# A change to a kernel

A Trainium2 kernel in Tile. Each change is traced through the code before it is run; then its result is given, and at the end why.

## The inputs

From the reference program:

~~~python
D_MODEL = 1024
BATCH = 1
SEQ = 512
DEPTH = 2
N_MIXERS = 2
DN_HEADS = 8
DN_HEAD_DIM = 128
DN_INNER = DN_HEADS * DN_HEAD_DIM
DN_CONV = 4
DN_CHUNK = 64
DN_IN_COLS = 4 * DN_INNER + 2 * DN_HEADS
CV_WIDTH = 31
MEM_LEN = 256
XA_HEADS = 4
XA_HEAD_DIM = D_MODEL // XA_HEADS
D_FF = 4 * D_MODEL
N_DN_LAYERS = (DEPTH + 1) // 2
N_CV_LAYERS = DEPTH // 2
RMS_EPS = 1e-6
LN_EPS = 1e-5
kernel_name = "hybrid_deltanet_conformer_xattn_trunk"
_drawn_inputs = setup_inputs
def setup_inputs(seed: int = 0) -> dict:
    key = jax.random.key(seed)
    ks = jax.random.split(key, 32)
    f32 = jnp.float32
    def nrm(k, shape, scale):
        return jax.random.normal(k, shape, f32) * scale
    def gain(k, shape):
        return 1.0 + 0.02 * jax.random.normal(k, shape, f32)
    dt = jax.random.uniform(ks[6], (N_DN_LAYERS, DN_HEADS), f32, 1e-3, 1e-1)
    return {
        "x": jax.random.normal(ks[0], (BATCH, SEQ, D_MODEL), f32),
        "mem": jax.random.normal(ks[1], (BATCH, MEM_LEN, D_MODEL), f32),
        "dn_norm": gain(ks[2], (N_DN_LAYERS, D_MODEL)),
        "dn_w_in": nrm(ks[3], (N_DN_LAYERS, D_MODEL, DN_IN_COLS), D_MODEL ** -0.5),
        "dn_w_conv": nrm(ks[4], (N_DN_LAYERS, DN_CONV, 3 * DN_INNER), DN_CONV ** -0.5),
        "dn_a_log": jnp.log(jax.random.uniform(ks[5], (N_DN_LAYERS, DN_HEADS), f32, 1.0, 16.0)),
        "dn_dt_bias": dt + jnp.log(-jnp.expm1(-dt)),
        "dn_out_norm": gain(ks[7], (N_DN_LAYERS, DN_HEAD_DIM)),
        "dn_w_out": nrm(ks[8], (N_DN_LAYERS, DN_INNER, D_MODEL), DN_INNER ** -0.5),
        "cv_norm": gain(ks[9], (N_CV_LAYERS, D_MODEL)),
        "cv_w_pw1": nrm(ks[10], (N_CV_LAYERS, D_MODEL, 2 * D_MODEL), D_MODEL ** -0.5),
        "cv_b_pw1": nrm(ks[11], (N_CV_LAYERS, 2 * D_MODEL), 0.02),
        "cv_w_dw": nrm(ks[12], (N_CV_LAYERS, CV_WIDTH, D_MODEL), CV_WIDTH ** -0.5),
        "cv_b_dw": nrm(ks[13], (N_CV_LAYERS, D_MODEL), 0.02),
        "cv_ln_g": gain(ks[14], (N_CV_LAYERS, D_MODEL)),
        "cv_ln_b": nrm(ks[15], (N_CV_LAYERS, D_MODEL), 0.02),
        "cv_w_pw2": nrm(ks[16], (N_CV_LAYERS, D_MODEL, D_MODEL), D_MODEL ** -0.5),
        "cv_b_pw2": nrm(ks[17], (N_CV_LAYERS, D_MODEL), 0.02),
        "xa_norm": gain(ks[18], (DEPTH, D_MODEL)),
        "xa_mem_norm": gain(ks[19], (DEPTH, D_MODEL)),
        "xa_w_q": nrm(ks[20], (DEPTH, D_MODEL, D_MODEL), D_MODEL ** -0.5),
        "xa_w_kv": nrm(ks[21], (DEPTH, D_MODEL, 2 * D_MODEL), D_MODEL ** -0.5),
        "xa_w_o": nrm(ks[22], (DEPTH, D_MODEL, D_MODEL), D_MODEL ** -0.5),
        "mlp_norm": gain(ks[23], (DEPTH, D_MODEL)),
        "mlp_w_up": nrm(ks[24], (DEPTH, D_MODEL, D_FF), D_MODEL ** -0.5),
        "mlp_w_down": nrm(ks[25], (DEPTH, D_FF, D_MODEL), D_FF ** -0.5),
        "final_norm": gain(ks[26], (D_MODEL,)),
    }
def setup_inputs(seed=0):
    import zlib
    import numpy as np
    out = dict(_drawn_inputs(seed))
    spreads = {}
    factors = {'dn_norm': 2.832,
     'dn_out_norm': 4.828,
     'cv_norm': 7.231,
     'cv_b_pw1': 7.209,
     'cv_b_dw': 3.95,
     'cv_ln_g': 6.89,
     'cv_ln_b': 7.95,
     'cv_b_pw2': 4.931,
     'xa_norm': 8.0,
     'xa_mem_norm': 8.0,
     'final_norm': 2.812}
    for name, (base, spread) in spreads.items():
        noise = np.random.default_rng([zlib.crc32(name.encode()), seed]).standard_normal(out[name].shape)
        drawn = base * np.exp(spread * noise) if base else spread * noise
        out[name] = __import__('jax').numpy.asarray(drawn.astype(out[name].dtype))
    for name, factor in factors.items():
        out[name] = (out[name] * factor).astype(out[name].dtype)
    return out
~~~

## The kernel

This version passes the check below. Parts that the changes do not touch are left out, as marked.

~~~python
from contextlib import ExitStack, nullcontext
import concourse.bass as bass
import concourse.tile as tile
from concourse import mybir
from concourse.masks import make_identity
from concourse._compat import with_exitstack
F32 = mybir.dt.float32
F32R = mybir.dt.float32r
AF = mybir.ActivationFunctionType
ALU = mybir.AluOpType
AX = mybir.AxisListType
P = 128
# ... lines 13 to 19 left out
OFF = {n: 8 * i for i, n in enumerate(_VECS)}
# ... lines 21 to 31 left out
def tile_trunk(ctx, tc, xT, memT, x_d, mem_d, prm_d, adt_d, bdw_d, tap_d, fin_d, w_ab, w_kq, w_v, w_z, w_dno, w_pw1, w_pw2,
               w_q, w_k, w_vv, w_o, w_up, w_dn, yT):
# ... lines 34 to 36 left out
    wp = ctx.enter_context(tc.tile_pool(name="wp", bufs=2))
    fsp = ctx.enter_context(tc.tile_pool(name="fsp", bufs=3))
# ... lines 39 to 42 left out
    def nm(s):
        cnt[0] += 1
        return f"{s}_{cnt[0]}"
    def slot(dt=F32, s="u", shape=(P, NT)):
        return up.tile(list(shape), dt, tag="u", name=nm(s))
    def psum(s="ps"):
        return psp.tile([P, NT], F32, tag="ps", name=nm(s))
    def small(n, s="sm"):
        return sp.tile([P, n], F32, tag="sm", name=nm(s))
    def const(shape, s, dt=F32):
        return cp.tile(list(shape), dt, tag=s, name=s)
    def tt(e, o, a, b, op):
        return e.tensor_tensor(out=o, in0=a, in1=b, op=op)
    def stt(o, a, s, b, op0, op1):
        return dve.scalar_tensor_tensor(out=o, in0=a, scalar=s, in1=b, op0=op0, op1=op1)
    def ts(e, o, a, s1, op0, s2=None, op1=None):
        if op1 is None:
# ... lines 60 to 80 left out
    raw0 = wp.tile([P, 1024], F32, tag="raw", name="raw0", bufs=RAWB)
# ... lines 82 to 97 left out
    tri_le = const([P, P], "tri_le")
    pool.affine_select(out=tri_le, in_=ones, pattern=[[1, P]], compare_op=ALU.is_ge, fill=0.0,
                       base=0, channel_multiplier=-1)
    tri_gt = const([P, P], "tri_gt")
    pool.affine_select(out=tri_gt, in_=ones, pattern=[[-1, P]], compare_op=ALU.is_gt, fill=0.0,
                       base=0, channel_multiplier=1)
    piece(act, 1)
    ones_r = const([P, P], "ones_r", F32R)
    pool.tensor_copy(ones_r, ones)
    tri_mid = const([P, P], "tri_mid")
    ts(pool, tri_mid, tri_le, tri_le[:, 63:64], ALU.subtract)
    ind = const([P, 4], "ind")
    headm = const([P, 8], "headm")
    eps_rms = const([P, 1], "eps_rms")
    pool.memset(eps_rms, EPS)
    eps_ln = const([P, 1], "eps_ln")
    pool.memset(eps_ln, LN_EPS)
# ... lines 115 to 121 stand in the diff
        for hf in range(n):
            put(key, hf)
    def plan_kv(layer, lo=0, hi=8):
        for i in range(lo, hi):
            if i < 4:
                plan(("K", layer, i), w_k[layer, i])
            else:
                plan(("V", layer, i - 4), w_vv[layer, i - 4])
    def plan_x(layer):
        for h in range(4):
            plan(("xq", layer, h), w_q[layer, h])
        for h in range(4):
            plan(("xo", layer, h), w_o[layer, h])
    def plan_mlp(layer):
        for kind, g in MLP_ORDER:
# ... lines 137 to 153 stand in the diff
            src = {"k": w_kq[gq * 4 + i], "q": w_kq[gq * 4 + 2 + i], "z": w_z[j], "v": w_v[j]}[kind]
            plan((kind, j), src)
    plan_kv(0)
    for i in range(4):
        plan(("do", i), w_dno[i])
    plan_x(0)
    plan_mlp(0)
    for i in range(8):
        srcs[("pw1", i)] = w_pw1[i]
        srcs[("K", 1, i) if i < 4 else ("V", 1, i - 4)] = w_k[1, i] if i < 4 else w_vv[1, i - 4]
    for kind, i in CONV_SEQ:
        if kind == "p":
            put(("pw1", i // 2), i % 2)
        elif kind == "k":
            put(("K", 1, i // 2) if i < 8 else ("V", 1, i // 2 - 4), i % 2)
    for i in range(4):
        plan(("pw2", i), w_pw2[i])
    plan_x(1)
    plan_mlp7(1)
    ws = {"next": 0, "split": 0, "load": 1, "raw": {0: raw0}, "hl": {}}
    def raw_tile(s="raw"):
        return wp.tile([P, 1024], F32, tag="raw", name=nm(s), bufs=RAWB)
    def wload():
# ... lines 177 to 183 stand in the diff
        ws["split"] += 1
# ... lines 185 to 191 stand in the diff
            ins = [act.copy(h, raw)]
        if u < 4:
            tc.keep_in_program_order(ins[0])
        gp = kind == "pw1" and 2 * i + hf > 6 or j and kind == "K" and i == 1 and hf == 0
        ins.append(tt(pool if gp else dve, lo, raw, h.bitcast(F32), ALU.subtract))
        if not gp:
            ws["ins"] = ins[1]
# ... lines 199 to 204 stand in the diff
        while ws["load"] <= need[min(i + NRAW + 1, len(order) - 1)]:
            wload()
        while ws["split"] < min(i + (NW if i > 2 else (1, 2, 2)[i]), len(order)):
            wsplit()
# ... lines 209 to 242 stand in the diff
        pe.matmul(ps, wh, xl, start=False, stop=False)
        pe.matmul(ps, wl, xh, start=False, stop=last)
    def wk(w, k):
        c = slice(k * P, (k + 1) * P)
        return w[0][:, c], w[1][:, c]
    def proj(w, xs, ps, k0=0, k1=KT, inside=None):
        for k in range(k0, k1):
            mm3(ps, wk(w, k), xs[k], k == 0, k == KT - 1)
            if inside and k in inside:
                inside[k]()
    def halves(key, hf, xs, reg, name, cut=4, inside=None):
        st = {}
        def first():
            st["w"] = wnext(key, hf)
            reg[name] = psum("h")
            proj(st["w"], xs, reg[name], 0, cut)
        return [first, lambda: proj(st["w"], xs, reg[name], cut, 8, inside)]
    def proj_moving(w, hf, q, xs, pss, cs_=None):
        for c, ps in enumerate(pss):
            if cs_ is not None and c not in cs_:
                continue
            cs = slice(c * P, (c + 1) * P)
            for kk in range(2):
                k = q * 4 + hf * 2 + kk
                xh, xl = xs[k]
                s = slice(kk * 512, (kk + 1) * 512)
                pe.matmul(ps, xh[:, cs], w[0][:, s], start=k == 0, stop=False)
                pe.matmul(ps, xh[:, cs], w[1][:, s], start=False, stop=False)
                pe.matmul(ps, xl[:, cs], w[0][:, s], start=False, stop=k == KT - 1)
    def split(src, s):
        h = slot(F32R, s + "h")
        act.copy(h, src)
        lo = slot(F32R, s + "l")
        tt(dve, lo, src, h.bitcast(F32), ALU.subtract)
        return h, lo
    urgent = []
    def run(mains, sides):
        last = max(int(k[0]) for k in sides) + 1
        for i in range(max(len(mains), last)):
            low = ws.get("ins")
            if i < len(mains):
                mains[i]()
            with ExitStack() as stack:
                if low is not None and i > FENCE:
# ... lines 287 to 301 left out
    class Norm:
        def __init__(self, gname):
            self.g, self.acc, self.xs, self.n = gname, None, [], 0
# ... lines 305 to 307 left out
        def parts(self, t, h, pin=lambda i: i):
            xh = slot(F32R, "xh")
            pin(act.activation(xh, h, AF.Copy, scale=pc(self.g, t)))
            xl = slot(F32R, "xl")
            pin(stt(xl, h, pc(self.g, t), xh.bitcast(F32), ALU.mult, ALU.subtract))
            self.xs.append((xh, xl))
        def square(self, h):
# ... lines 315 to 317 left out
            if self.acc is None:
                self.acc = sq
            else:
                tt(dve if self.n == KT else pool, self.acc, self.acc, sq, ALU.add)
            if self.n == KT:
                self.hl = split(self.acc, "sq")
# ... lines 324 to 336 left out
        def spread(self):
# ... lines 338 to 340 left out
            ws["rb"] = act.copy(self.rb, ps2)
            tc.keep_in_program_order(ws["rb"])
# ... lines 343 to 346 left out
    class DeltaNet:
        def __init__(self, norm):
# ... lines 349 to 356 left out
            self.DB, self.fs = {}, {}
            self.S = [None, None]
        def gates_in(self):
            self.ab = slot(s="ab")
            tc.keep_in_program_order(tt(dve, self.ab[0:32, :], self.ps.pop("ab")[0:32, :], self.n.rb[0:32, :], ALU.mult))
            dve.tensor_copy(self.tok, self.n.tok)
        def gates(self):
# ... lines 364 to 401 left out
            stt(spl, lg, -2.0, mx, ALU.mult, ALU.subtract)
# ... lines 403 to 419 left out
        def decay_sums(self):
# ... lines 421 to 423 left out
            act.copy(v, ps[:, 0:P])
            for a in (1, 3):
                rs = slice(32 * a, 32 * a + 32)
                tt(dve, v[rs], ps[rs, 0:P], v[rs].bitcast(F32), ALU.subtract)
# ... lines 428 to 431 left out
        def decay(self, hs):
# ... lines 433 to 438 left out
            for h in hs:
# ... lines 440 to 444 left out
                pool.affine_select(out=c4(dt), in_=c4(dt), pattern=[[0, 4], [1, P]], compare_op=ALU.is_ge, fill=0.0,
                                   base=0, channel_multiplier=-1)
                self.DtM[h] = dt
        def conv_raw(self, ps):
            raw = wp.tile([P, 542], F32, tag="cv", name=nm("cv"), bufs=NCV)
            pool.memset(raw[:, 0:3], 0.0)
            tt(dve, raw[:, 3:515], ps, self.n.rb, ALU.mult)
            return raw
        def conv_taps(self, raw, ti, npool):
            w = [pc("w_conv", ti * 4 + j) for j in range(4)]
            a = slot(s="cva")
            act.activation(a, raw[:, 0:512], AF.Copy, scale=w[0])
            for j in range(1, 4):
                if j <= npool:
                    b = slot(s="cvq")
                    act.activation(b, raw[:, j:j + 512], AF.Copy, scale=w[j])
                    tt(pool, a, a, b, ALU.add)
                else:
                    stt(a, raw[:, j:j + 512], w[j], a, ALU.mult, ALU.add)
            return a
        def silu(self, d, key, pin=False):
            ins = act.activation(d[key], d[key], AF.Silu)
            if pin:
                tc.keep_in_program_order(ins)
        def ev_k(self, h):
            self.M["k", h] = self.conv_raw(self.ps.pop(("k", h)))
        def tap_k(self, h):
            self.KT[h] = self.conv_taps(self.M.pop(("k", h)), 8 + h, CONV_K)
        def ev_q(self, h):
            self.M["q", h] = self.conv_raw(self.ps.pop(("q", h)))
        def tap_q(self, h):
            self.M["q", h] = self.conv_taps(self.M["q", h], h, CONV_Q)
        def k2(self, h):
            hc = slice(h * 4, h * 4 + 4)
# ... lines 479 to 484 left out
            for c in range(4):
                cs = slice(c * P, (c + 1) * P)
# ... lines 487 to 490 left out
            act.copy(kt, ps)
# ... lines 492 to 501 left out
        def q2(self, h):
            hc = slice(h * 4, h * 4 + 4)
            kT, qT = self.KT[h], self.M.pop(("q", h))
            ps = psum("ai")
            for c in range(4):
                cs = slice(c * P, (c + 1) * P)
                pe.matmul(ps[:, cs], kT[:, cs], qT[:, cs], start=True, stop=True)
            ai = self.DtM.pop(h)
# ... lines 510 to 512 left out
        def q3(self, h):
            ps, sq = psum("qt"), slot(s="sqq")
            for c in range(4):
                cs = slice(c * P, (c + 1) * P)
                pe.transpose(ps[:, cs], self.QT[h][:, cs], ident)
            for c in range(4):
                cs = slice(c * P, (c + 1) * P)
# ... lines 520 to 523 left out
        def fs_in(self, h):
            gq, bt, n = h // 4, c4(self.BT[h]), h % 4 * 4
            if gq not in self.DB:
                self.DB[gq] = fsp.tile([P, 1024], F32, tag="fs", name=nm("DB"))
                pool.memset(self.DB[gq], 0.0)
            db = self.DB[gq].rearrange("p (i n) -> p i n", n=32)
            for b in range(4):
                bs = slice(32 * b, 32 * b + 32)
                (dve.tensor_copy if gq else act.copy)(db[bs, :, n:n + 4], bt[bs, :, bs].rearrange("p c i -> p i c"))
        def fs_begin(self, gq):
            X = fsp.tile([P, 1024], F32, tag="fs", name=nm("X"))
            pool.memset(X, 0.0)
            pool.memset(X[:, 0:1024:33], 1.0)
            FT = fsp.tile([P, 1024], F32, tag="fs", name=nm("FT"))
            dve.transpose(out=FT, in_=self.DB.pop(gq))
            self.fs[gq] = FT, X
        def fs_steps(self, gq, j0, j1):
            B3, X3 = [t.rearrange("p (i j) -> p i j", j=32) for t in self.fs[gq]]
            for j in range(j0, min(j1, 31)):
                n, w = 31 - j, j + 1
                tmp = slot(s="fst")
                t3 = tmp[:, 0:n * w].rearrange("p (i j) -> p i j", j=w)
                tt(dve, t3, B3[:, w:32, j:w].to_broadcast([P, n, w]),
                   X3[:, j:w, 0:w].to_broadcast([P, n, w]), ALU.mult)
                tt(dve, X3[:, w:32, 0:w], X3[:, w:32, 0:w], t3, ALU.subtract)
        def fs_end(self, gq):
            t = fsp.tile([P, 1024], F32, tag="fs", name=nm("UB"))
            dve.transpose(out=t, in_=self.fs[gq][-1])
            self.fs[gq] = t.rearrange("p (i n) -> p n i", n=32)
        def mg_pre(self, h):
            u0, bt = slot(s="u0"), self.BT.pop(h)
            pool.memset(u0, 0.0)
            for b in range(4):
                bs = slice(32 * b, 32 * b + 32)
                pool.memset(c4(bt)[bs, :, bs], 0.0)
            self.M[h] = u0, bt
        def mg_a(self, h):
            (u0, bt), n = self.M[h], slice(h % 4 * 4, h % 4 * 4 + 4)
            for b in range(4):
                bs = slice(32 * b, 32 * b + 32)
                (act.copy if b % 2 else dve.tensor_copy)(c4(u0)[bs, :, bs], self.fs[h // 4][bs, n, :])
            x0 = slot(s="x0")
            dve.transpose(out=x0, in_=u0)
            self.M[h] = u0, x0, bt
        def mg_w(self, h):
            u0, x0, bt = self.M[h]
# ... lines 570 to 574 left out
            self.M[h] = u0, u0, w, 1
        def mg_y(self, h):
            u0, y, w, n = self.M[h]
            ps = psum("mg")
            r = 128 - 32 * n
            k = slice(0, 128 if n == 1 else r + 32)
            cs = slice(32 * n, 128)
            for c in range(4):
                pe.matmul(c4(ps)[0:r, c, cs], c4(w)[k, c, 0:r], c4(y)[k, c, cs], start=True, stop=True)
            if n < 3:
                y = slot(s="y")
                act.copy(c4(y)[0:r, :, 32 * n + 32:128], c4(ps)[0:r, :, 32 * n + 32:128])
            tt(dve, c4(u0)[0:r, :, cs], c4(u0)[0:r, :, cs], c4(ps)[0:r, :, cs], ALU.add)
            self.M[h] = u0, y, w, n + 1
        def mg_end(self, h):
            self.mg_y(h)
            self.U[h] = self.M.pop(h)[0]
        def ev_v(self, h):
            self.M["v", h] = self.conv_raw(self.ps.pop(("v", h)))
        def tap_v(self, h):
            self.VT[h] = self.conv_taps(self.M.pop(("v", h)), 16 + h, CONV_V[h])
        def norm_k(self, gq):
            hs = slice(16 * gq, 16 * gq + 16)
# ... lines 598 to 612 left out
        def mm_z(self, gq, u, half):
            q, hf = u // 2, u % 2
            if u == 0 and half == 0:
                self.ps["z"] = [psum("z") for _ in range(4)]
            if half == 0:
                self.M["wz"] = wnext(("z", gq * 2 + q), hf)
            proj_moving(self.M["wz"], hf, q, self.xs, self.ps["z"], (0, 1) if half == 0 else (2, 3))
# ... lines 620 to 624 left out
        def rec(self, gq, c, step):
            cs = slice(c * P, (c + 1) * P)
            hs = [(i, 4 * gq + i, slice(i * P, (i + 1) * P)) for i in range(4)]
            egl = self.egd[:, 0:32]
            M = self.M
            def egt(h):
                return self.egd[:, 64 + 4 * h + c:65 + 4 * h + c]
            if step == 0:
                r = self.VB[gq, c]
                if c > 0:
# ... lines 635 to 638 left out
                    for i, h, isl in hs:
                        urgent.append(stt(r[:, isl], ps[:, isl], egt(h), self.VB[gq, c][:, isl], ALU.mult, ALU.subtract))
# ... lines 641 to 657 left out
            else:
                S0 = self.S[gq]
                if c < 3:
# ... lines 661 to 663 left out
                    S1 = slot(s="S")
# ... lines 665 to 739 left out
        ps = psum("mrs")
# ... lines 741 to 743 left out
    def mem_gain(layer, half):
# ... lines 745 to 747 left out
        for j in (2 * half, 2 * half + 1):
# ... lines 749 to 753 left out
            for i in range(2):
                ks = slice(i * 256, (i + 1) * 256)
                src = mem["m"][j][:, ks]
# ... lines 757 to 761 left out
    def kv_unit(layer, u):
# ... lines 763 to 765 left out
        if u < 8:
            if u % 2 == 0:
                mem["ps"] = psum("K")
            hf = u % 2
# ... lines 770 to 780 left out
        else:
            v = u - 8
            g, q, hf = v // 4, v // 2 % 2, v % 2
# ... lines 784 to 813 left out
        st = {}
# ... lines 815 to 911 left out
        st = {"first": []}
# ... lines 913 to 918 left out
        for kind, g in MLP_ORDER:
# ... lines 920 to 954 left out
    def conformer(norm, hres, nxt):
        xs = norm.xs
        st, xg = {}, {}
        bn = slot(s="bn")
        Y = [[slot(s="cy") for _ in range(2)] for _ in range(4)]
        for y in Y:
            nc.sync.dma_start(out=y[1], in_=bdw_d[512:1024].partition_broadcast(P))
        def pw_mm(m, hf):
            st[m, hf] = psum("pw")
            proj(wnext(("pw1", m), hf), xs, st[m, hf], inside={1: norm.stat} if (m, hf) == (0, 1) else None)
        def pw_ev(m):
            sg = slot(s="sg")
            tt(dve, sg, st.pop((m, 1)), norm.rb, ALU.mult)
            act.activation(sg, sg, AF.Sigmoid, bias=pc("b_pw1", 8 + m))
            a = slot(s="pa")
            tt(dve, a, st.pop((m, 0)), norm.rb, ALU.mult)
            if m == 0:
                x4 = c4(wp.tile([P, 544], F32, tag="cv", name=nm("xp"), bufs=NCV))
# ... lines 973 to 976 left out
            if m < NTAP:
                x7 = fsp.tile([P, 1024], F32, tag="fs", name=nm("x7"))[:, 0:1008].rearrange("p (q t) -> p q t", q=7)
                pool.memset(x7[:, :, 0:10], 0.0)
                stt(x7[:, 3:7, 8:136], c4(a), pc("b_pw1", m), c4(sg), ALU.add, ALU.mult)
                act.copy(x7[:, 0:3, 9:137], x7[:, 4:7, 8:136])
                todo.extend(dve_conv(m, x7))
                return
            x = wp.tile([P, 544], F32, tag="cv", name=nm("xg"), bufs=NCV)
# ... lines 985 to 993 left out
        todo, todo_p, acc = [], [], {}
        first = {"n": [], "moments": []}
        def behind(ins, f, *a):
            if ins is None:
# ... lines 998 to 1000 left out
        def pool_conv(m, x4):
            a = acc[m] = slot(s="ca")
# ... lines 1003 to 1013 left out
        def dve_conv(m, x7):
            def tap(d):
                w, u, e = pc("w_tap", m * 31 + 30 - d), d // 4, d % 4
                src = x7[:, 3 - e:7 - e, 8 - u:136 - u]
                if d == 0:
                    st["ca"] = psum("ca")
                    act.activation(c4(st["ca"]), src, AF.Identity, scale=w, bias=pc("b_dw", m))
                    return
                a = c4(st["ca"])
                first["tap"] = dve.scalar_tensor_tensor(out=a, in0=src, scalar=w, in1=a, op0=ALU.mult, op1=ALU.add)
                if d == 30:
                    acc[m] = slot(s="ca")
                    act.copy(acc[m], st.pop("ca"))
# ... lines 1027 to 1037 left out
            def join():
                assert st["share"] == 30
                first["tap"] = tt(dve, st["ca"], st["ca"], b, ALU.add)
                acc[m] = slot(s="ca")
                act.copy(acc[m], st.pop("ca"))
            todo_p.extend(lambda d=d: tap_p(d) for d in range(n, 31))
            return [lambda d=d: tap(d) for d in range(n)] + [join]
        def taps_pool(n):
            for _ in range(min(len(todo_p), n)):
                todo_p.pop(0)()
        def taps_dve(n):
            for _ in range(min(len(todo), n)):
                todo.pop(0)()
# ... lines 1051 to 1056 left out
        def turn(m):
            ps = psum("cvT")
            for r in range(4):
                pe.transpose(ps[:, r * P:(r + 1) * P], acc[m][:, r * P:(r + 1) * P], ident)
            del acc[m]
            for r in range(4):
                y = ps[:, r * P:(r + 1) * P]
                act.copy(Y[r][m // 4][:, m % 4 * P:m % 4 * P + P], y)
            turned.add(m)
        def conv(m, js):
# ... lines 1067 to 1078 left out
            if js[-1] == 3:
                del TAPS[m], xg[m]
                ps = st.pop(("cv", m)).rearrange("p (j r c) -> p j r c", j=4, r=4)
# ... lines 1082 to 1086 left out
        def ln():
# ... lines 1088 to 1095 left out
            for hf in range(2):
                for r in range(4):
                    y = Y[r][hf]
                    ts(dve, y, y, mv[:, 2 * r:2 * r + 1], ALU.subtract, rs[:, r:r + 1], ALU.mult)
        ss = []
        def ln_out(m):
# ... lines 1102 to 1106 left out
            if m % 2 == 0:
                ss.append(split(a, "ls"))
# ... lines 1109 to 1111 left out
            tt(dve, ll, a, lh.bitcast(F32), ALU.subtract)
            ss.append((lh, ll))
        after = {}
        for i, what in CONV_AFTER:
            after.setdefault(i, []).append(what)
        gate, stack = [], ExitStack()
        for i, (kind, u) in enumerate(CONV_SEQ):
            if kind == "p":
                m, hf = divmod(u, 2)
                pw_mm(m, hf)
                if hf == 1:
# ... lines 1123 to 1129 left out
            taps_pool(2 if kind == "p" else 1)
            for what, m, *js in after.pop(i, ()):
# ... lines 1132 to 1139 left out
            gate = [x for x in (ws["ins"], mem.get("kf")) if x is not None] if i >= 15 else []
        assert not after
        new = []
        for m in range(8):
            ps = psum("pw2")
            proj(wnext(("pw2", m // 2), m % 2), ss, ps)
# ... lines 1146 to 1154 left out
    ws["split"], ws["hl"][0] = 1, hl0
    ws["raw"].pop(0)
    pin = tc.keep_in_program_order
    for i in range(4):
        s = slice(i * 256, (i + 1) * 256)
        pin(act.copy(hl0[0][:, s], raw0[:, s]))
        pin(tt(dve, hl0[1][:, s], raw0[:, s], hl0[0][:, s].bitcast(F32), ALU.subtract))
        for k in (2 * i, 2 * i + 1):
            n0.parts(k, xin[k], pin)
            if k == 0:
                wab3 = wab.rearrange("p (k x) -> p k x", k=KT)
                pin(act.copy(ab3[:, :, 0:16], wab3))
                pin(tt(dve, ab3[:, :, 16:32], wab3, ab3[:, :, 0:16].bitcast(F32), ALU.subtract))
    ss0, xtok = small(4, "ss0"), []
    def x_tok(c):
        t = fsp.tile([P, 1024], F32, tag="fs", name=nm("xt"))
# ... lines 1171 to 1188 left out
    at = {}
    def main(kind, h):
        at[kind, h] = len(mains)
        k2 = (kind, h) == ("k", 2)
        mains.extend(halves((kind, h // 2), h % 2, n0.xs, D.ps, (kind, h), 3 if k2 else 4, {CUT_G: D.gates} if k2 else None))
    def mm_ab():
        w = wnext(("k", 0), 0)
        D.ps["ab"], D.ps["k", 0] = psum("ab"), psum("h")
        for k in range(KT):
            (xh, xl), (wh, wl), ps = n0.xs[k], wk(w, k), D.ps["k", 0]
            ab = D.ps["ab"]
            pe.matmul(ps, wh, xh, start=k == 0, stop=False)
            pe.matmul(ps, wl, xh, start=False, stop=False)
            if k:
                pe.matmul(ab[0:32, :], abp[:, 32 * k:32 * k + 32], xh, start=False, stop=False)
            pe.matmul(ps, wh, xl, start=False, stop=k == KT - 1)
            if k == 0:
                pe.matmul(ab[0:32, :], abp[:, 0:32], xh, start=True, stop=False)
            pe.matmul(ab[0:16, :], abp[:, 32 * k:32 * k + 16], xl, start=False, stop=k == KT - 1)
    mains.extend([mm_ab, lambda: None, lambda: None, lambda: None])
    at["k", 0] = 2
    for kind, gq in DN_ORDER:
        at[kind, "g", gq] = len(mains)
        if kind == "z":
# ... lines 1213 to 1215 left out
        else:
            for h in range(4 * gq, 4 * gq + 4):
                if (kind, h) != ("k", 0):
                    main(kind, h)
    at["kv"] = len(mains)
    for u in range(16):
        mains.append(lambda u=u: kv_unit(0, u))
    S.at(T_STAT + 1, 0, n0.spread)
    S.at(T_STAT + 1, 0, D.gates_in)
    for h in range(8):
        uk = max(at["k", h] + 1, T_STAT + 1)
        uq, uv = at["q", h] + 1, at["v", h] + 1
        for u, ev, t, tap, d, key, lag in ((uk, D.ev_k, TAPK.get(h, uk), D.tap_k, D.KT, h, LAG[0]),
                                           (uq, D.ev_q, TAPQ.get(h, uq), D.tap_q, D.M, ("q", h), LAG[1]),
# ... lines 1230 to 1233 left out
            if (t, rank) == (T_DEC - 1, 5):
                S.at(T_DEC, 3, D.silu, d, key, True)
            else:
                S.at(t + lag, rank + 0.1, D.silu, d, key)
# ... lines 1238 to 1245 left out
    for i, hh in enumerate(([4, 5], [6, 7])):
# ... lines 1247 to 1252 left out
    for gq in range(2):
# ... lines 1254 to 1262 left out
        for i in range(4):
            h = 4 * gq + i
            S.at(f0 + nf - 4 + i, 5, D.mg_pre, h)
            for j, f in enumerate((D.mg_w, D.mg_y, D.mg_y, D.mg_end)):
# ... lines 1267 to 1290 left out
    def do_mm(q, m):
        if m % 2 == 0:
            wdo[0] = wnext(("do", 2 * q + m // 4), m // 2 % 2)
        ps = psum("do")
# ... lines 1295 to 1298 left out
        ps = do_mm(0, m)
# ... lines 1300 to 1304 left out
        mains.append(lambda m=m: do_first(m))
# ... lines 1306 to 1327 left out
    h = xattn(1, n4, h, n5)
    def mlp7(layer, norm, hres):
        xs = norm.xs
        acc, first = {}, []
        gt = []
        def turn(i):
            n, m, c = i // 4, i // 2 % 2, i % 2
            ps, a = psum("hT"), slot(s="acc")
            for j in range(4):
                pe.transpose(ps[:, j * P:(j + 1) * P], hres[4 * m + j][:, n * 256 + c * P:n * 256 + c * P + P], ident)
            act.copy(a, ps)
            acc[n, m, c] = a
        def up_ev(ps):
            t = slot(s="rl")
            stt(t, ps, 0.0, norm.rb, ALU.max, ALU.mult)
            u = slot(s="u2")
            act.activation(u, t, AF.Square)
# ... lines 1345 to 1438 stand in the diff
                w = wnext(("up", layer, g * 4 + i // 2), i % 2)
                ps = psum("up")
                proj(w, xs, ps, inside={1: norm.stat} if (g, i) == (0, 1) else None)
                first.append(ps)
                if (g, i) == (0, 0):
                    continue
# ... lines 1445 to 1460 stand in the diff
NSLOT = 69
# ... lines 1462 to 1472 stand in the diff
FENCE = 9
T_STAT = 5
CUT_G = 5
T_DEC = 13
NW = 3
CONV_K, CONV_Q, CONV_V = 0, 1, (1, 1, 0, 0, 1, 1, 0, 0)
DEC1 = (39, 45)
K2 = (16, 15, 18, 19, 45, 46, 49, 48)
Q2 = (18, 20, 22, 23, 48, 50, 50, 53)
Q3 = (24, 25, 27, 29, 55, 56, 57, 59)
FS = ((22, 9), (52, 8))
MG = (36, 68)
V2 = (10, 9)
MGAIN = 12
ONORM = (74, 88)
HO = 77
REC = (44, 75)
# ... lines 1490 to 1502 left out
CONV_AFTER.sort(key=lambda a: (a[0], "ctdsml".find(a[1][0])))
CONV_AFTER += [(_i, ("o", _m)) for _m, _i in enumerate((29, 29, 30, 30, 30, 31, 31, 31))]
# ... lines 1505 to 1507 left out
def _pack_a(np, w, order=None):
    t = _tiles_a(np, w)
    if order is not None:
# ... lines 1511 to 1533 left out
def _layout(np, i):
# ... lines 1535 to 1554 left out
    r["fin"] = f(i["final_norm"])
# ... lines 1556 to 1570 left out
    r["w_dn"] = np.stack([np.concatenate([(_pack_b if j else _pack_a)(
        np, i["mlp_w_down"][j][g * 1024:(g + 1) * 1024]) for g in range(4)]) for j in range(2)])
    return r
def kernel(**inputs):
# ... lines 1575 to 1579 left out
    args = [nc.dram_tensor(n, a.shape, mybir.dt.from_np(a.dtype), kind="ExternalInput").ap()
            for n, a in arrays.items()]
    args.append(nc.dram_tensor("yT", (512, 1024), F32, kind="ExternalOutput").ap())
# ... lines 1583 to 1585 left out
    y = np.asarray(r.results[0]["yT"]).reshape(4, 128, 1024).transpose(1, 0, 2)
    return np.ascontiguousarray(y).reshape(1, 512, 1024)
~~~

## The check

Each version is built for the chip and then run in the instruction-level simulator with its race detector on. The run must end, and the outputs must be finite and agree with the reference within bounds. A version can fail by a data race, a semaphore race, a deadlock, NaN or inf, wrong values, a read of memory that it has not written, or a refusal by the build. The simulator fills memory that was never written with NaN and refuses most reads of bytes that still belong to an earlier tile. Tile gives a tile its slot at its first write; tiles of one tag take their slots in the order in which the code first writes them, while other ready work may be reordered; a deadlock over slots is found when the kernel is built.

## Change 1, to the kernel above

~~~diff
--- before.py
+++ after.py
@@ -115,7 +115,7 @@
     order, srcs, loads, need = [], {}, [], []
     def put(key, hf, src=None):
         order.append((key, hf))
-        loads.append((srcs[key] if src is None else src)[:, hf * 1024:(hf + 1) * 1024])
+        loads.append([(srcs[key] if src is None else src)[:, hf * 1024:(hf + 1) * 1024]])
         need.append(len(loads) - 1)
     def plan(key, src, n=2):
         srcs[key] = src
@@ -137,17 +137,18 @@
             for i in range(4):
                 plan((kind, layer, g * 4 + i), (w_up if kind == "up" else w_dn)[layer, g * 4 + i])
     base7 = {}
+    def block(layer, g, b, h):
+        return w_dn[layer, g * 4 + BLOCKS7.index(b)][:, h * 1024:(h + 1) * 1024]
     def plan_mlp7(layer):
         for g in range(4):
             for i in range(4):
                 plan(("up", layer, g * 4 + i), w_up[layer, g * 4 + i])
             n = base7[g] = len(loads)
             for b, h in LOADS7:
-                loads.append(w_dn[layer, g * 4 + "11 21 12 22".split().index(b)][:, h * 1024:(h + 1) * 1024])
-            at = {bh: n + i for i, bh in enumerate(LOADS7)}
+                loads.append([block(layer, g, b, h)])
             for u in range(14):
                 order.append((("dn7", g), u))
-                need.append(max([at[bh] for bh in NEEDS7[ORDER7[u // 2][1]](u % 2)] + need[-1:]))
+                need.append(n + NEED7[u])
     for kind, gq in DN_ORDER:
         for i in range(2):
             j = gq * 2 + i
@@ -177,7 +178,7 @@
         u = ws["load"]
         ws["load"] += 1
         raw = raw_tile()
-        nc.sync.dma_start(out=raw, in_=loads[u])
+        nc.sync.dma_start(out=raw, in_=loads[u][0])
         ws["raw"][u] = raw
     def wsplit():
         u = ws["split"]
@@ -185,7 +186,7 @@
         while ws["load"] <= need[u]:
             wload()
         (kind, i, *j), hf = order[u]
-        raw = combos7(i, hf) if kind == "dn7" else ws["raw"].pop(need[u])
+        raw = combos7(1, i, hf) if kind == "dn7" else ws["raw"].pop(need[u])
         h = wp.tile([P, 1024], F32R, tag="wh", name=nm("wh"), bufs=NW)
         lo = wp.tile([P, 1024], F32R, tag="wl", name=nm("wl"), bufs=NW)
         with tc.issue_after(ws["rb"].ins) if u == 4 else nullcontext():
@@ -199,6 +200,8 @@
         if u < 4:
             tc.keep_in_program_order(ins[1])
         ws["hl"][u] = (h, lo)
+        if kind == "dn7":
+            after7(1, i, hf)
     def wnext(key, hf):
         i = ws["next"]
         assert order[i] == (key, hf), (order[i], key, hf)
@@ -209,34 +212,26 @@
         ws["next"] += 1
         return ws["hl"].pop(i)
     T7 = {}
-    def combos7(g, u):
+    def combos7(layer, g, u):
+        name, h = ORDER7[u // 2][1], u % 2
+        if name in ("11", "21", "22"):
+            return ws["raw"][base7[g] + LOADS7.index((name, h))]
+        return T7[h if name != "T3" else ("3", h)]
+    def after7(layer, g, u):
         raw, (name, h) = ws["raw"], (ORDER7[u // 2][1], u % 2)
-        base = base7[g]
-        def b(k):
-            return raw[base + LOADS7.index((k, h))]
-        def fs(s):
-            return fsp.tile([P, 1024], F32, tag="fs", name=nm(s))
+        def b(k, f=raw.get):
+            return f(base7[g] + LOADS7.index((k, h)))
         if name == "11":
-            T7["3", h] = fs("t3")
-            tt(pool, T7["3", h], b("22"), b("12"), ALU.subtract)
-            T7["2", h] = fs("t2") if h == 0 else raw_tile("t2")
-            tt(pool, T7["2", h], T7["3", h], b("11"), ALU.add)
-            return b("11")
-        if name == "T1":
-            t = raw.pop(base + LOADS7.index(("12", h)))
-            tt(dve, t, t, raw.pop(base + LOADS7.index(("11", h))), ALU.subtract)
-            return t
-        if name == "T2":
-            return T7["2", h]
-        if name == "22":
-            return raw.pop(base + LOADS7.index(("22", h)))
-        if name == "T3":
-            return T7.pop(("3", h))
-        if name == "21":
-            t = b("21")
-            tt(pool, T7["2", h], t, T7["2", h], ALU.subtract)
-            return raw.pop(base + LOADS7.index(("21", h)))
-        return T7.pop(("2", h))
+            T7["3", h] = fsp.tile([P, 1024], F32, tag="fs", name=nm("t3"))
+            tt(dve, T7["3", h], b("12"), b("22"), ALU.add)
+        elif name == "T3":
+            T7[h] = b("12", raw.pop)
+            tt(dve, T7[h], T7[h], b("11", raw.pop), ALU.add)
+        elif name == "21":
+            tt(dve, T7[h], T7[h], b("22"), ALU.add)
+        elif name == "22":
+            b("22", raw.pop)
+            tt(dve, T7[h], T7[h], b("21", raw.pop), ALU.add)
     def mm3(ps, wk, xk, first, last):
         (wh, wl), (xh, xl) = wk, xk
         pe.matmul(ps, wh, xh, start=first, stop=False)
@@ -1345,94 +1340,105 @@
             return u
         def pair(t):
             return [t[0][:, 0:256], t[1][:, 0:256]], [t[0][:, 256:512], t[1][:, 256:512]]
-        def operands(u0, u1):
-            o = {}
-            a11, a21, a12, a22 = u0[:, 0:256], u0[:, 256:512], u1[:, 0:256], u1[:, 256:512]
-            x, y = slot(s="s12"), slot(s="s34")
-            tt(pool, x[:, 0:256], a21, a22, ALU.add)
-            tt(pool, x[:, 256:512], x[:, 0:256], a11, ALU.subtract)
-            tt(pool, y[:, 256:512], a12, x[:, 256:512], ALU.subtract)
-            tt(pool, y[:, 0:256], a11, a21, ALU.subtract)
+        def early(o, u0):
+            tt(dve, u0[:, 256:512], u0[:, 256:512], u0[:, 0:256], ALU.subtract)
+            o["11"], o["R3"] = pair(split(u0, "a"))
+        def late(o, u0, u1):
+            x, y, r = slot(s="s12"), slot(s="s4"), slot(F32R, "s4")
+            tt(dve, x[:, 256:512], u1[:, 256:512], u0[:, 256:512], ALU.subtract)
+            tt(dve, x[:, 0:256], u0[:, 0:256], x[:, 256:512], ALU.subtract)
+            o["S1"], o["R2"] = pair(split(x, "s"))
             o["12"], o["22"] = pair(split(u1, "a"))
-            o["S1"], o["S2"] = pair(split(x, "s"))
-            o["S3"], o["S4"] = pair(split(y, "s"))
-            return o
-        def plain(u0):
-            t = slot(F32R, "a11")
-            act.copy(t[:, 0:256], u0[:, 0:256])
-            tt(dve, t[:, 256:512], u0[:, 0:256], t[:, 0:256].bitcast(F32), ALU.subtract)
-            return [t[:, 0:256], t[:, 256:512]]
+            tt(dve, y[:, 0:256], u1[:, 0:256], x[:, 256:512], ALU.subtract)
+            act.copy(r[:, 0:256], y[:, 0:256])
+            tt(dve, r[:, 256:512], y[:, 0:256], r[:, 0:256].bitcast(F32), ALU.subtract)
+            o["S4"] = [r[:, 0:256], r[:, 256:512]]
         def dn7(g, ops):
-            bank, st = {}, {}
+            bank = {}
+            def part(left, w, ps, c, h, opens):
+                for kk in range(2):
+                    k, s = 2 * h + kk, slice(kk * 512, kk * 512 + 512)
+                    xh, xl = [t[:, c * P:(c + 1) * P] for t in ops[k][left]]
+                    pe.matmul(ps, xh, w[0][:, s], start=opens and k == 0, stop=False, skip_group_check=True)
+                    pe.matmul(ps, xl, w[0][:, s], start=False, stop=False, skip_group_check=True)
+                    pe.matmul(ps, xh, w[1][:, s], start=False, stop=k == 3, skip_group_check=True)
             def product(i):
-                left, _, key, opens = ORDER7[i]
+                left, right, key, opens = ORDER7[i]
                 if opens:
                     bank[key] = [psum("dn") for _ in range(2)]
-                for h in range(2):
-                    w = wnext(("dn7", g), 2 * i + h)
-                    for c in range(2):
-                        ps = bank[key][c]
-                        for kk in range(2):
-                            k, s = 2 * h + kk, slice(kk * 512, kk * 512 + 512)
-                            xh, xl = [t[:, c * P:(c + 1) * P] for t in ops[k][left]]
-                            pe.matmul(ps, xh, w[0][:, s], start=opens and k == 0, stop=False, skip_group_check=True)
-                            pe.matmul(ps, xl, w[0][:, s], start=False, stop=False, skip_group_check=True)
-                            pe.matmul(ps, xh, w[1][:, s], start=False, stop=k == 3, skip_group_check=True)
-                        if h == 1:
-                            after(i + 1, c, ps)
-            def added(e, a, b, s):
-                t = slot(s=s)
-                tt(e, t, a, b, ALU.add)
-                return t
-            def done(n, m, c, ps, other):
-                acc[n, m, c] = added(dve, ps, other, "acc")
-                if g == 3:
-                    final(n, m, c)
-            def after(i, c, ps):
-                if i == 1:
-                    t1 = slot(s="t1")
-                    act.copy(t1, ps)
-                    st["12", c] = added(pool, t1, acc[0, 1, c], "v12")
-                    st["t1", c] = t1
-                elif i == 2:
-                    t5 = slot(s="t5")
-                    act.copy(t5, ps)
-                    t = added(pool, t5, acc[1, 1, c], "v22")
-                    st["22", c] = added(pool, t, st["t1", c], "w22")
-                elif i == 3:
-                    st["12", c] = added(dve, ps, st["12", c], "u2")
-                    st["21", c] = added(pool, st["t1", c], acc[1, 0, c], "v21")
-                elif i == 4:
-                    done(0, 1, c, ps, st["12", c])
-                elif i == 5:
-                    done(1, 1, c, ps, st["22", c])
-                elif i == 6:
-                    done(0, 0, c, ps, acc[0, 0, c])
+                ws_ = [wnext(("dn7", g), 2 * i)]
+                if (g, i) == (3, 6):
+                    ws_.append(wnext(("dn7", g), 13))
+                    todo = [(0, 0), (0, 1), (1, 0), (1, 1)]
                 else:
-                    done(1, 0, c, ps, st["21", c])
+                    todo = [(0, 0), (1, 0), (0, 1), (1, 1)]
+                for c, h in todo:
+                    if h == len(ws_):
+                        ws_.append(wnext(("dn7", g), 2 * i + 1))
+                    part(left, ws_[h], bank[key][c], c, h, opens)
+                    if h == 1:
+                        evict(right, c, bank[key][c])
+            def into(key, c, ps, op=ALU.add):
+                k = key + (c,)
+                if k not in acc:
+                    acc[k] = slot(s="acc")
+                    act.copy(acc[k], ps)
+                else:
+                    tt(dve, acc[k], acc[k], ps, op)
+                return acc[k]
+            def evict(right, c, ps):
+                last = g == 3
+                if right == "11":
+                    m = into(("m",), c, ps)
+                    if last:
+                        into((0, 0), c, m)
+                        into(("b",), c, m, ALU.subtract)
+                elif right == "T3":
+                    into((0, 1), c, ps, ALU.subtract)
+                elif right == "T1":
+                    into((1, 1), c, ps)
+                elif right == "21":
+                    into((0, 0), c, ps)
+                    if last:
+                        final(0, 0, c, True)
+                elif right == "T2":
+                    b = into(("b",), c, ps)
+                    if last:
+                        into((1, 1), c, b)
+                        final(1, 1, c, True)
+                        into((0, 1), c, b)
+                        into((1, 0), c, b, ALU.subtract)
+                elif right == "22":
+                    into((0, 1), c, ps)
+                    if last:
+                        final(0, 1, c, False)
+                else:
+                    into((1, 0), c, ps)
+                    if last:
+                        final(1, 0, c, False)
             for i in range(7):
                 product(i)
         fin = {}
-        def final(n, m, c):
+        def final(n, m, c, opens):
             x = acc[n, m, c]
             rows = slice(n * 256 + c * P, n * 256 + c * P + P)
             gs = slice(m * 512, m * 512 + 512)
             ss = small(1)
             act.activation(slot(s="fq"), x, AF.Square, accum_out=ss)
-            if m == 1:
+            if opens:
                 b, y = small(1), slot(s="y")
                 ts(dve, b, ss, 1.0 / 1024, ALU.mult, EPS, ALU.add)
                 tt(dve, y, x, gt[0][:, gs], ALU.mult)
-                fin[n, c] = y, b
+                fin[n, c] = y, b, slice(m * 512, m * 512 + 512)
                 return
-            y1, b = fin.pop((n, c))
+            y1, b, gs1 = fin.pop((n, c))
             sd, rc, y = small(1), small(1), slot(s="y")
             act.activation(sd, ss, AF.Sqrt, bias=b, scale=1.0 / 1024)
             dve.reciprocal(rc, sd)
             act.activation(y1, y1, AF.Copy, scale=rc)
             stt(y, x, rc, gt[0][:, gs], ALU.mult, ALU.mult)
-            (act if (n, c) == (1, 1) else nc.sync).dma_start(out=yT[rows, 512:1024], in_=y1)
-            nc.sync.dma_start(out=yT[rows, 0:512], in_=y)
+            (act if (n, c) == (1, 1) else nc.sync).dma_start(out=yT[rows, gs1], in_=y1)
+            nc.sync.dma_start(out=yT[rows, gs], in_=y)
         for g in range(4):
             ops, us = [{} for _ in range(4)], []
             for i in range(8):
@@ -1445,16 +1451,16 @@
                 while first:
                     us.append(up_ev(first.pop(0)))
                     if len(us) % 2:
-                        ops[len(us) // 2]["11"] = plain(us[-1])
+                        early(ops[len(us) // 2], us[-1])
                     else:
-                        ops[len(us) // 2 - 1].update(operands(us[-2], us[-1]))
+                        late(ops[len(us) // 2 - 1], us[-2], us[-1])
                 if g == 0 and i > 1:
                     turn(i - 2)
             if g == 0:
                 turn(6)
                 turn(7)
             if g == 3:
-                gt.append(raw_tile("gt"))
+                gt.append(fsp.tile([P, 1024], F32, tag="fs", name=nm("gt")))
                 nc.sync.dma_start(out=gt[0], in_=fin_d.partition_broadcast(P))
             dn7(g, ops)
     mlp7(1, n5, h)
@@ -1462,11 +1468,11 @@
 NCV = 6
 NRAW = 3
 RAWB = 6
+BLOCKS7 = ["11", "21", "12", "22"]
 LOADS7 = [(_b, _h) for _h in range(2) for _b in ("11", "12", "22")] + [("21", 0), ("21", 1)]
-ORDER7 = [("11", "11", "a", True), ("S1", "T1", "c", True), ("S2", "T2", "b", True), ("S4", "22", "c", False),
-          ("S3", "T3", "b", False), ("12", "21", "a", False), ("22", "T4", "b", False)]
-NEEDS7 = {"11": lambda h: [("11", h), ("12", h), ("22", h)], "T1": lambda h: [], "T2": lambda h: [], "22": lambda h: [],
-          "T3": lambda h: [], "21": lambda h: [("21", h)], "T4": lambda h: []}
+NEED7 = (2, 5, 5, 5, 5, 5, 6) + (7,) * 7
+ORDER7 = [("11", "11", "a", True), ("R3", "T3", "b", True), ("S1", "T1", "c", True), ("12", "21", "d", True),
+          ("R2", "T2", "b", False), ("S4", "22", "c", False), ("22", "T4", "e", True)]
 DN_ORDER = (("k", 0), ("q", 0), ("z", 0), ("v", 0), ("k", 1), ("q", 1), ("z", 1), ("v", 1))
 LAG = (0, 0, 1)
 WARM = 9
~~~

### Trace

1. Hunks in order.
- `put` wraps each load in a one-element list.
- `block` and `BLOCKS7` replace the inline index; `need` for dn7 becomes `n + NEED7[u]`.
- `wload` reads `loads[u][0]`.
- `wsplit` calls `combos7(1, i, hf)`, then `after7(1, i, hf)`.
- `combos7`/`after7` form weight combinations on VectorE in tags "raw" and "fs", where GpSimd and VectorE made them before.
- `operands`/`plain` become `early`/`late` (tag "u").
- `dn7` gets PSUM keys a to e and running sums `("m",c)` and `("b",c)`.
- `final` takes `opens`; `gt` moves from "raw" to "fs"; the tables change.

2. Lists of loads. Both printed appenders, `loads.append([(srcs[key] ...` and `loads.append([block(...)])`, wrap; `wload` unwraps with `[0]`. Load 0 is preset by `"load": 1, "raw": {0: raw0}`. `BLOCKS7` holds the order of the old string split, so the addressed weights are the same.

3. `NEED7` against `LOADS7`. Load order is 11h0, 12h0, 22h0, 11h1, 12h1, 22h1, 21h0, 21h1, at offsets 0 to 7. Unit 0 (11 h0) also needs 12h0 and 22h0 for `after7`: offset 2. Unit 1: 5. Units 2 to 5 use loaded blocks: 5. Unit 6 is 21 h0: 6. Unit 7: 7, and 7 from there on. The length is 7+7 = 14, matching `range(14)`.

4. Is each weight name written before it is read?
- Units 0, 1 read raw 11; `after7` writes `T7["3", h]` = b12+b22.
- Units 2, 3 read that; `after7` sets `T7[h] = b("12", raw.pop)` and adds b11, popped: T1 = b11+b12.
- Units 4, 5 split T1.
- Units 6, 7 split 21, then add b22: T2 = b11+b12+b22.
- Units 8, 9 split T2.
- Units 10, 11 split 22, then pop 22 and add popped 21: T4 = b11+b12+b22+b21.
- Units 12, 13 split T4.

Each in-place update follows, in code, the split or the addition that reads the old value, and Tile orders the write after the read. Every `pop` happens once per g and h.

5. Left operands. `early`: u0's right half becomes a21−a11 = R3. `late`: x right = a22−R3 = a11−a21+a22 = R2; x left = a11−R2 = a21−a22 = S1; y = a12−R2 = S4. `pair(split(x, "s"))` gives columns 0:256 to "S1" and 256:512 to "R2", as named. `late` reads u0 after the in-place update, which its formulas assume. The unwritten half of y is never read. r is F32R, written whole by a copy and a subtraction, so the matmul operands are rounded ones.

6. Do the seven products give AB? With b = T3 product + T2 product − a11·b11:
b = (a21−a11)(b12+b22) + (a11−a21+a22)(b11+b12+b22) − a11b11 = −a21b11 + a22(b11+b12+b22).
- C11: m + a12b21. Correct.
- C22: S1·T1 + b = a21b11+a21b12−a22b11−a22b12 + b = a21b12+a22b22. Correct.
- C12: −R3·T3 + b + (S1·T1 + S4·b22) = C22 − (a21−a11)(b12+b22) + (a12−a22+a21−a11)b22 = a11b12+a12b22. Correct.
- C21: −b + a22·T4 = a21b11+a22b21. Correct.

7. Do the evictions see those sums? Bank b is read at T3 holding only R3·T3, then T2 accumulates on it (`opens` False), so T2's read holds both. Bank c likewise for T1 and then 22. `into` copies on the first touch even for a subtraction; would T3 lose its sign? No: `turn(0..7)` filled every acc[n,m,c] before `dn7(0, ops)`, turns 6 and 7 just ahead of it. `("m",c)` and `("b",c)` are first touched by additions at g=0; the subtraction into b happens only at g=3. All sums are linear over g, so folding m and b once at g=3 is exact in meaning.

8. PSUM flags. `start=opens and k == 0` clears the 2 KiB bank once per opened tile; the output is the full 512 columns. Reopened products write with start False where the bits are set. The Trainium skill's PSUM page says a synchronised read in the middle of an accumulation group is allowed and that VectorE and ScalarE do not change the bits. Two engines' accesses of one bank within one tile are serialized by Tile. Each VectorE eviction has one PSUM input, the other being SBUF.

9. PSUM tiles: at product 3, b, c, d take six, with a releasable after its evictions. The old order held a, b, c together, also six. e opens after b's last read. The pool size is left out, but the demand that must coexist is unchanged.

10. Raw slots, RAWB = 6. When 21h0 and 21h1 load, 12, 22 (both halves) and the two 21s make six; 11h0 and 11h1 must be released. Load 6 is emitted in `wnext` of unit 2; units 2 and 3 were already split (`NW` = 3, so unit 1's call split unit 3), with 11's last read in their `after7`. Load 7 is emitted at unit 3. The next g's up0 load is emitted at unit 10, by which time units 10 and 11 are split, freeing four. Going into a g, load 5 is emitted while up7 is unsplit: seven tiles for six slots. Up7's split depends on its own earlier load and earlier "wh" slots, not on load 5, so it proceeds and frees the slot. No cycle.

11. "fs", three slots: `t3` h0, `t3` h1 and, at g=3, `gt`. At g=3 the t3 pair is emitted at `wnext` of up6 and up7, ahead of gt, and g=2's pair ends at its units 2 and 3. Three fit.

12. "u", 69 slots. Ops per g: 4×(2+2+2+1) = 28, as before (6+1 per k). Worst at g=0's last `late`: hres 8, acc 6, xs 16, rb 1, ops 28, about 5 temporaries: 64. In g≥1: xs 16, acc 8, m and b 4, ops 28, rb 1 = 57 plus temporaries. Next-g operands wait only on earlier matmuls, and `into` allocates nothing after g=0.

13. Weight buffers at (3, 6): `wnext` 12 then 13 before any part. Unit 13 is the last order entry, so its call splits nothing new; two held of three. Elsewhere the second call follows both h=0 parts, as before.

14. `final`. Opens (0,0) at 21 and (1,1) at T2; closes (0,1) at 22 and (1,0) at T4, so `fin.pop((n, c))` finds its key. acc00 has m folded in at product 0; acc11 has b just added. gs1 and gs cover the two distinct halves of each row. Four open `b` smalls at once equals the old peak.

15. Weighing: algebra, lifetimes, slots and flags all close. The riskiest access is the in-place reuse of raw 12 as `T7[h]` through unit 13, which fills all six raw slots; the release `b("11", raw.pop)`, emitted before the 21 loads, closes it. Unseen slot counts remain a small risk. The forecast is that it passes.

Verdict before the run: it passes the check (chance of passing: 88 in 100).

### Result

The version passed the check. It also gave the right result on a Trainium2 chip.

## Why change 1 passed

A near version deadlocked:

~~~text
DeadlockException: Deadlock detected!
Tile raw_2562_12590 (needed by I-12591, InstDMACopy from kernel.py::181) is waiting for a slot of tag 'raw' of pool 'wp' (bufs=6); all of that tag's slots are held by gt_2550_12526, raw_2505_12338, raw_2506_12340, raw_2515_12382, raw_2516_12384, raw_2559_12572.
If the tiles on a line above must be live at the same time, raise bufs= for their tag or give some of them another tag.
  line 1589, in kernel: with tile.TileContext(nc) as tc:
~~~

From that version to this one:

~~~diff
--- before.py
+++ after.py
@@ -1461,5 +1461,5 @@
                 turn(7)
             if g == 3:
-                gt.append(raw_tile("gt"))
+                gt.append(fsp.tile([P, 1024], F32, tag="fs", name=nm("gt")))
                 nc.sync.dma_start(out=gt[0], in_=fin_d.partition_broadcast(P))
             dn7(g, ops)
~~~

The place most easily broken is the count of "raw" slots in the last pass, g = 3. `T7[h] = b("12", raw.pop)` keeps each 12 tile alive, updated in place, until units 12 and 13 are split. Both 22 tiles and both 21 tiles stay until units 10 and 11, where `b("22", raw.pop)` and `b("21", raw.pop)` let them go. Unit 7 needs load 7 by `NEED7`, so six blocks are live together, and `RAWB = 6` is exactly full.

The near version put `gt` in "raw" as well. It is read until `final`, so seven tiles had to share six slots. Its message lists `gt_2550_12526` among the holders. The other five are likely the 12 and 22 tiles of both halves (raw_2505, raw_2506, raw_2515, raw_2516) and 21 h0 (raw_2559), with raw_2562 the 21 h1 load. Units 10 and 11 cannot be split before unit 7, which waits for that load.

`gt.append(fsp.tile([P, 1024], F32, tag="fs", name=nm("gt")))` keeps it right: "fs" has `bufs=3`, for two `t3` tiles and `gt`. The slot counts come from the code; the rule that tiles live at once must fit in `bufs` is the message's.

The trace in hindsight. The forecast was right. Step 10 counted the six live "raw" tiles and step 11 placed `gt` beside the two `t3` tiles in the three "fs" slots. Together they exclude the near version's deadlock, although step 15 named the reuse of the 12 tiles rather than the move of `gt` as the riskiest place.

Step 12 has one count too high: at g=0's last `late` only turns 0 to 4 have been written, because `turn(5)` follows it in the same iteration, so `acc` holds five tiles, not six, and the sum is about 63. The error is on the safe side of the 69 slots and changes no conclusion.

The other recounts agree: 14 entries in `NEED7`, 28 operand tiles, 57 "u" tiles for g≥1, and six PSUM tiles for b, c and d. Steps 9 and 14 leaned on old peaks because the PSUM and "sm" pool sizes are left out. The pass settles that this build found room in the pools and that the product algebra agrees with the reference within bounds; the separate chip run settles the result there.

To carry over. When a weight-combination scheme keeps loaded tiles alive for in-place sums, count the live tiles of that tag at the last load against its `bufs`, including any long-lived tile, such as a gain vector, that shares the tag.
